# A change to a kernel

A Trainium2 kernel in raw Bass. Each change is traced through the code before it is run; then its result is given, and at the end why.

## The inputs

From the reference program:

~~~python
D_MODEL = 1024
BATCH = 1
SEQ = 256
DEPTH = 2
D_FF = 2816
NORM_EPS = 1e-6
LRU_WIDTH = 512
LRU_HEADS = 8
LRU_HEAD_DIM = LRU_WIDTH // LRU_HEADS
LRU_CONV_WIDTH = 4
LRU_C = 8.0
MLA_HEADS = 8
QK_NOPE_DIM = 64
QK_ROPE_DIM = 32
V_HEAD_DIM = 64
Q_LORA_RANK = 384
KV_LORA_RANK = 256
ROPE_THETA = 10000.0
Q_BLOCK = 128
CONV_CH = 512
CONV_WIDTH = 31
N_BRANCH = 3
IN_A = 2 * LRU_WIDTH
IN_B = Q_LORA_RANK + KV_LORA_RANK + QK_ROPE_DIM
IN_C = 2 * CONV_CH
IN_G = N_BRANCH * D_MODEL
D_IN = IN_A + IN_B + IN_C + IN_G
MAX_POS_OFFSET = 4096
HEAD_DIM = 64
FOX_HEADS = 4
NSA_HEADS = 8
NSA_KV_GROUPS = 2
DIL_HEADS = 4
MIX_WIDTH = (FOX_HEADS + NSA_HEADS + DIL_HEADS) * HEAD_DIM
DIL_PATTERNS = ((128, 1), (512, 4), (2048, 16))
ROPE_THETA_2 = 500000.0
ROPE_DIM = HEAD_DIM // 4
CMP_BLOCK = 32
CMP_STRIDE = 16
CMP_HIDDEN = 4 * HEAD_DIM
SEL_BLOCK = 64
SEL_TOPK = 16
NSA_WINDOW = 512
CONV_WIDTH_2 = 3
RMS_EPS = 1e-6
NEG_INF = -1e30
FORCE_SCORE = 1e9
N_IN = sum(IN_SPLITS)
def setup_inputs(seed=0):
    out = dict(first_inputs(seed))
    for name, value in second_inputs(seed + 1).items():
        if name != "x":
            out[name + "_2"] = value
    return out
def setup_inputs(seed=0):
    import zlib
    import numpy as np
    out = dict(_drawn_inputs(seed))
    spreads = {}
    factors = {'ffn1_norm': 3.328,
     'lru_b_gate': 32.303,
     'q_norm': 8.0,
     'kv_norm': 5.043,
     'conv_ln_g': 2.842,
     'ffn2_norm': 3.959,
     'b_nsa_gate_2': 8.0,
     'cmp_pos_k_2': 4.987,
     'conv_b_2': 4.937,
     'conv_ln_b': 5.925,
     'conv_b_out': 3.657}
    for name, (base, spread) in spreads.items():
        noise = np.random.default_rng([zlib.crc32(name.encode()), seed]).standard_normal(out[name].shape)
        drawn = base * np.exp(spread * noise) if base else spread * noise
        out[name] = __import__('jax').numpy.asarray(drawn.astype(out[name].dtype))
    for name, factor in factors.items():
        out[name] = (out[name] * factor).astype(out[name].dtype)
    return out
~~~

## The kernel

This version passes the check below. Parts that the changes do not touch are left out, as marked.

~~~python
import concourse.bass as bass
from concourse import mybir
from contextlib import ExitStack
import numpy as np
F32 = mybir.dt.float32
F32R = mybir.dt.float32r
I32 = mybir.dt.int32
ACT = mybir.ActivationFunctionType
ALU = mybir.AluOpType
AX = mybir.AxisListType
T = 256
P = 128
D = 1024
KT = D // P
DEPTH = 2
FF = 2816
FT = FF // P
HALF = FT // 2
BLOCK = P * P
RAW_SLOTS = 2
SPLIT_SLOTS = 4
AHEAD = 3
# ... lines 23 to 26 left out
RAW_UNITS1 = 2
# ... lines 28 to 31 left out
FFN_UNITS = [16] * FT + [HALF] * (2 * KT)
UNIT_ORDER1 = ([("pa", i) for i in range(4)]
# ... lines 34 to 37 left out
               + [("O", i) for i in range(5)])
# ... lines 39 to 44 stand in the diff
QKV_HEADS, NOPE, ROPE, VD = 8, 64, 32, 64
MLA_SCALE = (NOPE + ROPE) ** -0.5
CONV_TAPS, LRU_TAPS = 31, 4
def columns(fields):
    at, out = 0, {}
# ... lines 50 to 59 left out
def first_steps():
# ... lines 61 to 73 left out
    for u in range(8):
        s.append(("B", u))
        if u == MU_AFTER:
# ... lines 77 to 89 stand in the diff
    def __init__(self, steps, freer=FREER, fixed=FIXED_BANK):
        self.mark, self.bank, self.freer = {}, {}, {}
        marks = 0
        self.freed_until, main, last, self.before = {"a": 0, "v": 0}, 0, {}, {}
        for kind, i in steps:
# ... lines 95 to 126 left out
        self.marks, self.last = marks, last
class Signal:
    def __init__(self, sem, per, ahead=0):
        self.sem, self.per, self.ahead = sem, per, ahead
# ... lines 131 to 138 left out
    last = {("lr", 0): ("li", 1), ("uq", 0): ("uq", 1), ("uq", 2): ("uq", 3), ("uk", 0): ("uv", 1)}
# ... lines 140 to 154 left out
KC, VC, NQ, KS, KW, FQ, FK, DQ, DK, FGATE = 0, 1, 2, 6, 7, 8, 10, 12, 14, 16
# ... lines 156 to 165 left out
MIX2_BESIDE = {0: [("R", 0), ("f", 8)], 1: [("win", 0), ("va", 0)], 2: [("win", 1), ("va", 1)], 3: [("win", 2), ("f", 4)], 4: [("win", 3)],
               5: [("win", 4), ("f", 5)], 7: [("ca", 0), ("cmp", 0)], 8: [("ca", 1), ("cmp", 1)], 9: [("ct", 0)],
# ... lines 168 to 174 stand in the diff
    values = lambda n: ("W" if n in LAST_OF_TILE else "V", n)
# ... lines 176 to 188 left out
WIN = 2 * 512 + 96
# ... lines 190 to 192 left out
UNITS2 = [8 if u == ("f", 8) else UNIT_BLOCKS2[u[0]] for u in UNIT_ORDER2] + FFN_UNITS
# ... lines 194 to 205 left out
CONST2, NCONST2 = columns([("perm", P), ("dil", 384), ("pick", FOX_HEADS * P), ("cmp_bias", 2 * SLOT), ("cmp_keep", 2 * SLOT),
# ... lines 207 to 212 stand in the diff
    with ExitStack() as ctx:
        def sbuf(name, shape, dt=F32, stack=ctx):
            return stack.enter_context(nc.sbuf_tensor(name, shape, dt))
        raw = sbuf("raw", [P, RAW_SLOTS, 16 * P])
        w_hi = sbuf("w_hi", [P, SPLIT_SLOTS, 16 * P], F32R)
        w_lo = sbuf("w_lo", [P, SPLIT_SLOTS, 16 * P], F32R)
        x = sbuf("x", [P, KT, T])
        h_hi = sbuf("h_hi", [P, KT, T], F32R)
        h_lo = sbuf("h_lo", [P, KT, T], F32R)
        const = sbuf("const", [P, NCONST])
        vec = sbuf("vec", [P, NVEC])
        scr = sbuf("scr", [P, KT, T])
        sq = sbuf("sq", [P, 2, T])
        acc = sbuf("acc", [P, T])
        std = sbuf("std", [P, T])
        rinv = sbuf("rinv", [P, T + 2])
# ... lines 229 to 242 left out
        with ExitStack() as phase:
# ... lines 244 to 250 left out
            conv = sbuf("conv", [P, 4, T], F32, phase)
            derived = sbuf("derived", [P, 64], F32, phase)
            probs1 = sbuf("probs1", [P, 2, 384], F32, phase)
            probs_t1 = sbuf("probs_t1", [P, 2, 384], F32, phase)
# ... lines 255 to 277 stand in the diff
        key_pe = q1[:, 5]
# ... lines 279 to 309 left out
        banks = [ctx.enter_context(nc.psum_tensor(f"bank{b}", [P, 512], F32)) for b in range(8)]
        def col(name, n=0, at=VEC1, rows=slice(0, P)):
            return vec[rows, at[name] + n:at[name] + n + 1]
        def signal(name, per=0, ahead=0):
            return Signal(ctx.enter_context(nc.semaphore(name)), per, ahead)
# ... lines 315 to 326 left out
            def out(self, group):
                return banks[self.g.bank[group]] if group in self.g.bank else None
            def done(self, layer, group, more=0):
                return self.done_sem(layer, self.g.mark[group] + more)
            def bank_free(self, layer, group):
                before = self.g.before[group]
                wrapped = before is None
                before = before or self.g.last[self.g.bank[group]]
                who, n = self.g.freer[before]
                s = self.freed[who]
                return s(layer, n - s.per) if wrapped else s(layer, n)
# ... lines 338 to 349 left out
            def freed_sem(self, group):
                return self.freed[self.g.freer[group][0]].sem
            def taken(self, layer, group, more=0):
                who, n = self.g.freer[group]
                return self.freed[who](layer, n + more)
        work1 = Work("1", layer_steps1())
# ... lines 356 to 373 left out
        n1 = Norms("1", 3, 3)
# ... lines 375 to 382 left out
        rate_ready = signal("rate_ready", 1)
# ... lines 384 to 412 stand in the diff
        m_hi_ready = signal("m_hi_ready", KT)
        m_split = signal("m_split", KT)
        max_ready = signal("max_ready", QKV_HEADS)
# ... lines 416 to 422 stand in the diff
        n2 = Norms("2", 4, 2)
# ... lines 424 to 454 left out
        hid2_made = signal("hid2_made", FT)
# ... lines 456 to 461 stand in the diff
                sp.wait_ge(stream.lo_ready.sem, more + (s - RAW_SLOTS + 1))
            sp.dma_start(raw[:, s % RAW_SLOTS, 0:n], src).then_inc(stream.raw_full[s % RAW_SLOTS].sem, 16)
        def split_hi(act, s, more=0, half=0):
            n, before = stream.units[s] * P, s - SPLIT_SLOTS
            act.wait_ge(stream.raw_full[s % RAW_SLOTS].sem, half * 16 + 16 * (s // RAW_SLOTS + 1))
# ... lines 467 to 473 stand in the diff
                act.wait_ge(stream.raw_full[s % RAW_SLOTS].sem, 16 * (s // RAW_SLOTS + 1))
                act.wait_ge(*work.done_sem(l, mark))
            at = slice(half * half_n, (half + 1) * half_n)
            act.activation(w_hi[:, s % SPLIT_SLOTS, at], raw[:, s % RAW_SLOTS, at],
                           ACT.Copy).then_inc(stream.hi_ready.sem if half else half_hi_ready.sem, 1)
        def split_lo_part(dve, l, s, half):
            half_n = stream.units[s] * P // 2
            at = slice(half * half_n, (half + 1) * half_n)
            if half:
                dve.wait_ge(stream.hi_ready.sem, s + 1)
            else:
                dve.wait_ge(*half_hi_ready(l, 2))
            last = dve.tensor_tensor(w_lo[:, s % SPLIT_SLOTS, at], raw[:, s % RAW_SLOTS, at],
                                     w_hi[:, s % SPLIT_SLOTS, at].bitcast(F32), ALU.subtract)
# ... lines 488 to 495 stand in the diff
            pe.wait_ge(stream.lo_ready.sem, more + (s + 1))
# ... lines 497 to 499 left out
            def until(self, s):
                while self.next <= min(s, self.units - 1):
                    self.one(self.next)
                    self.next += 1
        def product(pe, out, s, block, x_hi, x_lo, start, stop, skip=False):
            hi = w_hi[:, s % SPLIT_SLOTS, block * P:block * P + P]
            lo = w_lo[:, s % SPLIT_SLOTS, block * P:block * P + P]
            pe.matmul(out, hi, x_hi, start=start, stop=False, skip_group_check=skip)
            pe.matmul(out, hi, x_lo, start=False, stop=False, skip_group_check=skip)
            return pe.matmul(out, lo, x_hi, start=False, stop=stop, skip_group_check=skip)
# ... lines 510 to 528 left out
        def by_tiles(pe, work, l, groups, tile_ready, tile_used=None, stat_after=None, stat=None):
            outs = [(work.out(g)[:, half * T:half * T + T], s, half) for g, s in groups for half in range(2)]
            for k in range(KT):
# ... lines 532 to 540 left out
                if tile_used is not None and k < KT - 1:
# ... lines 542 to 547 stand in the diff
            pe.matmul(out, x_hi, hi, start=start, stop=False)
            pe.matmul(out, x_lo, hi, start=False, stop=False)
            return pe.matmul(out, x_hi, lo, start=False, stop=stop)
        def norm_pe(pe, work, nm, l, n, tokens=False):
            pe.wait_ge(*nm.sq_summed(l, KT * n + KT))
            pe.wait_ge(*work.bank_free(l, ("stat", n)))
# ... lines 554 to 570 left out
        def norm_act_root(act, work, nm, l, n, into, width=T, loaded=False):
# ... lines 572 to 577 left out
        def gain1(l, n, t):
            return const[:, bass.ds(t + (CONST["gain1"] + KT * (3 * l + n)), 1)]
# ... lines 580 to 591 left out
        def true_high(act, nm, l, gain, work, last_raw, beside=None):
            for t in range(KT):
                if t == KT // 2 and beside is not None:
                    beside()
                act.wait_ge(*nm.x_scaled(l, t + 1))
                act.wait_ge(*(nm.raw_used(l, t + 1) if t < KT - 1 else work.done(l, last_raw)))
                act.activation(h_hi[:, t], scr[:, t], ACT.Identity, scale=gain(t)).then_inc(nm.true_hi_ready.sem, 1)
# ... lines 599 to 784 left out
        def load_loop(sp, src, at, count, skip=0):
# ... lines 786 to 813 left out
        def softmax_act_exp(act, probs, row, parity, ready, signal_):
# ... lines 815 to 817 left out
            act.activation(probs[:, parity, P:384], probs[:, parity, P:384], ACT.Exp,
                           bias=row[:, 8 * parity + 1:8 * parity + 2],
# ... lines 820 to 830 left out
        def softmax_act_norm(act, probs, row, parity, ready, signal_):
            act.wait_ge(*ready)
            act.activation(probs[:, parity, 0:P], probs[:, parity, 0:P], ACT.Identity,
                           scale=row[:, 8 * parity + 4:8 * parity + 5])
            act.activation(probs[:, parity, P:384], probs[:, parity, P:384], ACT.Identity,
                           scale=row[:, 8 * parity + 5:8 * parity + 6]).then_inc(signal_.sem, 1)
        UNIT_OF = {u: n for n, u in enumerate(UNIT_ORDER1)}
        for u, same in ((("lr", 1), ("lr", 0)), (("li", 0), ("lr", 0)), (("li", 1), ("lr", 0)), (("uq", 1), ("uq", 0)),
                        (("uq", 3), ("uq", 2)), (("uk", 1), ("uk", 0)), (("uv", 0), ("uk", 0)), (("uv", 1), ("uk", 0))):
            UNIT_OF[u] = UNIT_OF[same]
# ... lines 841 to 846 stand in the diff
            weights_ready(pe, at1 + 1)
            by_tiles(pe, work, l, [(("pa", i), at1 + i) for i in range(2)], lambda k: n1.h_ready(l, KT + k + 1), n1.raw_used,
                     3, lambda: norm_pe(pe, work, n1, l, 1))
            weights_ready(pe, at1 + 2)
            by_tiles(pe, work, l, [(("pa", 2), at1 + 2)], lambda k: n1.true_ready(l, k + 1))
            for kind, i in STEPS1[3:]:
# ... lines 853 to 882 left out
                if kind == "V":
                    pe.wait_ge(*work.taken(l, ("T", 2 * i + 1)))
                    pe.wait_ge(*work.bank_free(l, g))
                    if i == 0:
                        pe.wait_ge(*work.taken(l, ("uv", 1)))
                    for e in range(2):
                        h = 2 * i + e
                        last = values_pe(pe, out[64 * e:64 * e + 64, 0:T],
# ... lines 891 to 933 stand in the diff
                    for half, k in order:
# ... lines 935 to 939 left out
        def lam_root_act(act, l):
            act.wait_ge(*lam_ready(l, 1))
            act.activation(derived[:, 28:32], derived[:, 24:28], ACT.Exp, scale=-1.0).then_inc(lam_exp.sem, 1)
        def mixer1_act(act, l, split):
            work, at1 = work1, LAYER1_AT[l] + MIX1_AT
            for kind, i in EVAC1:
# ... lines 946 to 958 stand in the diff
                        t, src = 2 * i + half, out[:, half * T:half * T + T]
# ... lines 960 to 964 left out
                    last.then_inc(work.freed_sem(g), 1)
                    if i == 1:
                        act.preload_act_table_set(SIGMOID)
                    if i == 2:
                        act.wait_ge(*ratio_ready(l, 1))
                        act.activation(r_g[:], r_g[:], ACT.Exp, scale=0.5).then_inc(root_ready.sem, 1)
                elif kind == "stat_lat":
                    split.until(at1 + UNIT_OF["pc", 0] + AHEAD)
                    act.wait_ge(*work.done(l, g))
                    act.activation(lat_acc[:, 0:T], out[:, 0:T], ACT.Ln, scale=1.0 / 384, bias=eps_col)
# ... lines 975 to 986 stand in the diff
                elif kind == "pa":
                    if i < RAW_UNITS1:
                        act.wait_ge(*work.taken(l, g))
                        act.activation(pad_r[:, i, LRU_TAPS - 1:], pad_r[:, i, LRU_TAPS - 1:], ACT.Identity, bias=col("b_pa", i))
                        act.activation(gelu[:, i], gelu[:, i], ACT.Gelu_apprx_tanh, bias=col("b_pa", 4 + i)).then_inc(pa_ready.sem, 1)
                    else:
                        act.wait_ge(*work.done(l, g))
                        act.activation(pad_r[:, i, LRU_TAPS - 1:], out[:, 0:T], ACT.Identity, bias=col("b_pa", i))
                        act.activation(gelu[:, i], out[:, T:2 * T], ACT.Gelu_apprx_tanh,
                                       bias=col("b_pa", 4 + i)).then_inc(work.freed_sem(g), 1)
# ... lines 997 to 1013 left out
                elif kind in ("lr", "li"):
                    act.wait_ge(*work.done(l, g))
                    into, bias = (r_g, "lru_br") if kind == "lr" else (i_g, "lru_bi")
# ... lines 1017 to 1020 left out
                    if g == ("li", 1):
# ... lines 1022 to 1030 left out
                        act.activation(ratio, r_g[:], ACT.Ln, scale=-2.0, bias=tiny_col)
# ... lines 1032 to 1037 stand in the diff
                    act.wait_ge(*work.done(l, g))
# ... lines 1039 to 1047 stand in the diff
                    if n >= 2:
                        act.wait_ge(*merge_step(l, n - 1))
                    last = act.activation(gate[:, i % 2], out[:, 0:T], ACT.Tanh, scale=0.5,
                                          bias=derived[:, BRANCH_VEC[kind] + i:BRANCH_VEC[kind] + i + 1])
                    if kind == "C":
                        act.activation(y_b[:, i % 2], out[:, T:2 * T], ACT.Identity,
# ... lines 1054 to 1062 stand in the diff
                    act.activation(std[:], out[:, 0:T], ACT.Ln, scale=1.0 / 512, bias=eps_col)
                    act.drain().then_inc(work.freed_sem(g), 1)
                    act.activation(std[:], std[:], ACT.Exp, scale=-0.5).then_inc(ln_std.sem, 1)
# ... lines 1066 to 1074 stand in the diff
                elif kind == "O":
# ... lines 1076 to 1106 left out
            yield
# ... lines 1108 to 1114 stand in the diff
                for pair, j in ((pair, j) for pair in range(2) for j in range(CONV_TAPS)):
# ... lines 1116 to 1128 left out
            def low_merged(i):
                dve.wait_ge(*m_hi_ready(l, i + 1))
                dve.tensor_tensor(m_lo[:, i], merged[:, i], m_hi[:, i].bitcast(F32), ALU.subtract).then_inc(m_split.sem, 1)
            def convolve(n):
                for _ in range(n):
                    next(tap, None)
# ... lines 1135 to 1141 stand in the diff
                        lam = vec[:, VEC1["lam"]:VEC1["lam"] + 4]
                        dve.tensor_scalar(derived[:, 36:40], lam, -1.0, None, ALU.mult)
# ... lines 1144 to 1150 stand in the diff
                        dve.drain()
                        dve.tensor_tensor(derived[:, 40:44], derived[:, 40:44], derived[:, 36:40], ALU.add)
# ... lines 1153 to 1161 stand in the diff
                    for j in range(LRU_TAPS):
                        w = col("lru_w", LRU_TAPS * i + j)
                        if j == 0:
                            dve.tensor_scalar(xa[:, i], pad_r[:, i, 0:T], w, col("lru_b", i), ALU.mult, ALU.add)
                        else:
                            dve.drain()
# ... lines 1168 to 1176 stand in the diff
                    dve.tensor_tensor(i_g[:], i_g[:], xa[:], ALU.mult)
# ... lines 1178 to 1184 stand in the diff
                    dve.drain()
                    dve.tensor_tensor(xa[:], xa[:], gelu[:], ALU.mult).then_inc(ya_made.sem, 1)
                elif kind == "stat_lat":
                    split.until(at1 + UNIT_OF["pc", 0] + AHEAD)
                    dve.wait_ge(*lat_std(l, 1))
                    for t in range(5):
                        gain = col("q_norm", t) if t < 3 else col("kv_norm", t - 3)
# ... lines 1192 to 1201 stand in the diff
                                             ALU.add, ALU.mult).then_inc(work.freed_sem(g), 1)
# ... lines 1203 to 1225 left out
                elif kind == "S":
# ... lines 1227 to 1237 stand in the diff
                        dve.wait_ge(*gate_ready(l, i + 1))
# ... lines 1239 to 1245 stand in the diff
                            low_merged(i - 1)
                        dve.wait_ge(*work.taken(l, g))
                        dve.scalar_tensor_tensor(sq[:, i % 2], gate[:, i % 2], 1.0, y_b[:, i % 2], ALU.add, ALU.mult)
                    else:
                        dve.wait_ge(*gate_ready(l, KT + i + 1))
                        dve.scalar_tensor_tensor(sq[:, i % 2], gate[:, i % 2], 1.0, out[:, T:2 * T], ALU.add,
                                                 ALU.mult).then_inc(work.freed_sem(g), 1)
                    dve.drain()
                    dve.tensor_tensor(merged[:, i], merged[:, i], sq[:, i % 2], ALU.add).then_inc(merge_step.sem, 1)
# ... lines 1255 to 1265 stand in the diff
                    dve.drain()
                    dve.tensor_tensor(conv[:], conv[:], std[:].unsqueeze(1).to_broadcast([P, 4, T]),
                                      ALU.subtract).then_inc(centred.sem, 1)
# ... lines 1269 to 1644 left out
            dve.drain().then_inc(work2.freed_sem(("O", i)), 1)
# ... lines 1646 to 1781 left out
        def packed(w, units, at, l, count=1):
# ... lines 1783 to 1785 left out
        block = ctx.enter_context(nc.Block())
# ... lines 1787 to 1837 left out
        def _(act):
# ... lines 1839 to 1847 left out
            for l in range(DEPTH):
                at = LAYER1_AT[l]
                split.until(at + FFN_AHEAD - 1)
                norm_act_root(act, work1, n1, l, 0, rinv)
# ... lines 1852 to 1858 stand in the diff
                split.until(at + FFN1_AT + FFN_AHEAD - 1)
# ... lines 1860 to 1956 left out
        for half in range(2):
# ... lines 1958 to 1965 left out
    pa, pb, pc, pg = np.split(w, [1024, 1696, 2720], axis=1)
    key = np.concatenate([np.zeros((D, 64), w.dtype), pe_swapped(pb[:, 640:672])], axis=1)
    lat = np.concatenate([pb[:, 0:640], key], axis=1)
    uq = i["w_uq"][l].reshape(384, QKV_HEADS, NOPE + ROPE)
    uq = np.concatenate([uq[..., :NOPE], pe_swapped(uq[..., NOPE:])], axis=-1)
    ukv = i["w_ukv"][l].reshape(256, QKV_HEADS, NOPE + VD)
    uk = np.ascontiguousarray(ukv[..., :NOPE]).reshape(256, -1)
    uv = np.ascontiguousarray(ukv[..., NOPE:]).reshape(256, -1)
# ... lines 1974 to 1982 left out
    for kind, n in UNIT_ORDER1:
# ... lines 1984 to 1995 left out
        elif kind in branches:
# ... lines 1997 to 2011 left out
    by = dict(b_pb=cols(np.concatenate([b[1024:1664], kpe])), b_pc=cols(b[1696:2720]), b_pa=cols(b[0:1024]),
              b_gate=cols(b[2720:]), lru_b=cols(i["lru_conv_b"][l]),
              lru_w=i["lru_conv_w"][l].T.reshape(4, P, LRU_TAPS).transpose(1, 0, 2).reshape(P, -1),
              lru_br=cols(np.ascontiguousarray(gb[:, 0:64]).ravel()), lru_bi=cols(np.ascontiguousarray(gb[:, 64:128]).ravel()),
              lam=cols(i["lru_lambda"][l]), q_norm=cols(i["q_norm"][l]), kv_norm=cols(i["kv_norm"][l]),
              dw_w=i["conv_dw_w"][l].T.reshape(4, P, CONV_TAPS).transpose(1, 0, 2).reshape(P, -1),
# ... lines 2018 to 2027 left out
    freq, phase = np.zeros((P, 1)), np.zeros((P, 1))
# ... lines 2029 to 2057 left out
    for kind, n in UNIT_ORDER2:
        if kind == "f":
            out.append(tiles_of(tiles, F_TILES[n]))
        elif kind in ("va", "vb"):
            out.append(unit(tile_blocks((va if kind == "va" else vb)[512 * n:512 * n + 512])))
        elif kind in ("ca", "cmp"):
# ... lines 2064 to 2071 left out
    by = dict(norm1=cols(i["attn_post_norm_2"][l]),
              norm3=cols(i["ffn_post_norm_2"][l]),
              b_forget=np.concatenate([i["b_forget_2"][l], np.zeros(P - FOX_HEADS, np.float32)])[:, None],
              b_nsa=np.tile(i["b_nsa_gate_2"][l][None], (P, 1)), pos_k=pos(i["cmp_pos_k_2"][l]), pos_v=pos(i["cmp_pos_v_2"][l]),
              w2k=tile_blocks(i["cmp_w2_k_2"][l]), w2v=tile_blocks(i["cmp_w2_v_2"][l]),
              conv_w=np.concatenate([cols(i["conv_w_2"][l, tap]) for tap in range(3)], axis=1), conv_b=cols(i["conv_b_2"][l]))
# ... lines 2078 to 2125 left out
~~~

## The check

Each version is built for the chip and then run in the instruction-level simulator with its race detector on. The run must end, and the outputs must be finite and agree with the reference within bounds. A version can fail by a data race, a semaphore race, a deadlock, NaN or inf, wrong values, a read of memory that it has not written, or a refusal by the build. The simulator fills memory that was never written with NaN and refuses most reads of bytes that still belong to an earlier tile.

## Change 1, to the kernel above

~~~diff
--- before.py
+++ after.py
@@ -39,6 +39,7 @@
 UNIT_BLOCKS1 = dict(pa=16, pb=16, lr=8, pc=16, uq=12, uk=16, A=12, B=12, C=12, O=16)
 MIX1_UNITS = [8 if u in (("O", 3), ("O", 4)) else UNIT_BLOCKS1[u[0]] for u in UNIT_ORDER1]
 UNITS1 = FFN_UNITS + MIX1_UNITS + FFN_UNITS
+PARTED1 = [dict(lr=0, uq=0, uk=0, A=8, B=8, C=8).get(u[0], n) for u, n in zip(UNIT_ORDER1, MIX1_UNITS)]
 MIX1_AT = len(FFN_UNITS)
 FFN1_AT = MIX1_AT + len(MIX1_UNITS)
 assert len(UNITS1) % SPLIT_SLOTS == 0
@@ -77,13 +78,18 @@
             s.append(("stat_mu", 0))
         if u == LN_AFTER:
             s.append(("stat_ln", 0))
-    return s + [("C", t) for t in range(8)] + [("O", i) for i in range(5)]
-MU_AFTER, LN_AFTER = 4, 6
+    for t in range(8 + GATES_AHEAD):
+        if t < 8:
+            s.append(("Cg", t))
+        if t >= GATES_AHEAD:
+            s.append(("C", t - GATES_AHEAD))
+    return s + [("O", i) for i in range(5)]
+MU_AFTER, LN_AFTER, GATES_AHEAD = 6, 7, 2
 STEPS1 = first_steps()
-EVAC1 = list(STEPS1)
+EVAC1 = [g for g in STEPS1 if g[0] != "Cg"]
 EVAC1.remove(("stat_lat", 0))
 EVAC1.insert(EVAC1.index(("pc", 0)), ("stat_lat", 0))
-FREER = dict(pb="a", pc="v", pa="a", stat_lat="a", uq="v", uk="a", uv="a", lr="a", li="a", S="v", T="a", V="v",
+FREER = dict(pb="a", pc="v", pa="a", stat_lat="a", uq="v", uk="a", uv="a", lr="a", li="a", S="v", T="a", V="a",
              A="v", C="a", B="v", O="v", stat_mu="v", stat_ln="a", stat="a", up="v", down="v") | {("pa", 0): "v", ("pa", 1): "v"}
 FIXED_BANK = dict(stat_lat=7, stat_mu=7, stat_ln=7, stat=7, T=6, V=7)
 class Groups:
@@ -168,7 +174,7 @@
                10: [("f", 6), ("c2", 0)], 11: [("cum", 0)], 12: [("SC", 0), ("f", 7)], 13: [("cum", 1), ("R", 6)],
                14: [("R", 7), ("TC", 0)], 16: [("J", 0)], 17: [("K", 0)], 18: [("K", 1)], 20: [("J", 1)], 21: [("K", 2)], 23: [("K", 3)],
                25: [("K", 4)], 27: [("K", 5)]}
-NOT_ON_PE = ("win",)
+NOT_ON_PE = ("win", "Cg")
 PROBS2 = 4
 def second_steps():
     s = list(MIX2_FIRST)
@@ -207,6 +213,7 @@
                            ("own", NSA_HEADS)])
 NVEC = max(NVEC1, NVEC2)
 ALL_UNITS = UNITS1 * DEPTH + UNITS2 * DEPTH
+PARTED = (FFN_UNITS + PARTED1 + FFN_UNITS) * DEPTH + UNITS2 * DEPTH
 LAYER1_AT = [l * len(UNITS1) for l in range(DEPTH)]
 LAYER2_AT = [DEPTH * len(UNITS1) + l * len(UNITS2) for l in range(DEPTH)]
 def build(nc, io):
@@ -255,23 +262,17 @@
             row1 = sbuf("row1", [P, 16], F32, phase)
             with ExitStack() as early:
                 lat = sbuf("lat", [P, 5, T], F32, early)
-                lat_hi = sbuf("lat_hi", [P, 5, T], F32R, early)
-                lat_lo = sbuf("lat_lo", [P, 5, T], F32R, early)
-            cv_hi = sbuf("cv_hi", [P, 4, T], F32R, phase)
-            cv_lo = sbuf("cv_lo", [P, 4, T], F32R, phase)
-            o1_hi = sbuf("o1_hi", [P, 4, T], F32R, phase)
-            o1_lo = sbuf("o1_lo", [P, 4, T], F32R, phase)
+                w_lat = sbuf("w_lat", [P, 22 * P], F32, early)
+            o1 = sbuf("o1", [P, 4, T], F32, phase)
+            sbuf("rest", [P, 3, 4, T], F32, phase)
             pad_r = sbuf("pad_r", [P, 4, T + LRU_TAPS - 1], F32, phase)
             gelu = sbuf("gelu", [P, 4, T], F32, phase)
             xa = sbuf("xa", [P, 4, T], F32, phase)
             a_t = sbuf("a_t", [P, 4, T], F32, phase)
             i_g = sbuf("i_g", [P, 4, T], F32, phase)
+            w_whole = sbuf("w_whole", [P, SPLIT_SLOTS * 4 * P], F32, phase)
             with ExitStack() as early:
-                xa_hi = sbuf("xa_hi", [P, 4, T], F32R, early)
-                xa_lo = sbuf("xa_lo", [P, 4, T], F32R, early)
                 r_g = sbuf("r_g", [P, 4, T], F32, early)
-            ya_hi = sbuf("ya_hi", [P, 4, T], F32R, phase)
-            ya_lo = sbuf("ya_lo", [P, 4, T], F32R, phase)
             gate = sbuf("gate", [P, 2, T], F32, phase)
             y_b = sbuf("y_b", [P, 2, T], F32, phase)
         rope_t = a_t[:].rearrange("p (e f) t -> p e (f t)", e=2)
@@ -384,29 +385,23 @@
         pa_ready = signal("pa_ready", RAW_UNITS1)
         lat_std = signal("lat_std", 1)
         lat_normed = signal("lat_normed", 1)
-        lat_hi_ready = signal("lat_hi_ready", 1)
-        lat_split = signal("lat_split", 1)
         key_turned = signal("key_turned", 1)
         key_rope_ready = signal("key_rope_ready", 1)
         q_nope_ready = signal("q_nope_ready", 4)
         q_ready = signal("q_ready", 4)
         sig_ready = signal("sig_ready", 4)
         xa_ready = signal("xa_ready", 1)
-        xa_hi_ready = signal("xa_hi_ready", 1)
-        xa_split = signal("xa_split", 1)
         decay_ready = signal("decay_ready", 1)
         ratio_ready = signal("ratio_ready", 1)
         root_ready = signal("root_ready", 1)
+        root_used = signal("root_used", 1)
         ya_made = signal("ya_made", 1)
-        ya_hi_ready = signal("ya_hi_ready", 1)
-        ya_split = signal("ya_split", 1)
         conv_ready = signal("conv_ready", 1)
         centred = signal("centred", 1)
         centred_sq = signal("centred_sq", 1)
         ln_std = signal("ln_std", 1)
         ln_made = signal("ln_made", 1)
-        cv_hi_ready = signal("cv_hi_ready", 1)
-        cv_split = signal("cv_split", 1)
+        cv_made = signal("cv_made", 1)
         gate_ready = signal("gate_ready", 16)
         merge_step = signal("merge_step", 24)
         x_mixed = signal("x_mixed", KT)
@@ -416,7 +411,6 @@
         exp_ready = signal("exp_ready", QKV_HEADS)
         sums_ready = signal("sums_ready", QKV_HEADS)
         probs_ready = signal("probs_ready", QKV_HEADS)
-        o_hi_ready = signal("o_hi_ready", 4)
         work2 = Work("2", layer_steps2(), FREER2, FIXED_BANK2)
         stream = Stream(ALL_UNITS, [(work1, l, mark) for l in range(DEPTH) for mark in used_marks1(work1.g.mark)]
                         + [(work2, l, mark) for l in range(DEPTH) for mark in used_marks2(work2.g.mark)])
@@ -456,6 +450,20 @@
         silu2_ready = signal("silu2_ready", FT)
         hid2_hi_ready = signal("hid2_hi_ready", FT)
         hid2_ready = signal("hid2_ready", FT)
+        LAT_BLOCKS = 10
+        def unit_kind(s):
+            return UNIT_ORDER1[s % len(UNITS1) - MIX1_AT]
+        def whole_part(s, block, blocks):
+            unit = unit_kind(s)
+            if unit == ("uk", 0):
+                return scr[:].rearrange("p k t -> p (k t)")[:, block * P:(block + blocks) * P]
+            if unit == ("uq", 2) and block >= LAT_BLOCKS:
+                return sq[:, 0, (block - LAT_BLOCKS) * P:(block - LAT_BLOCKS + blocks) * P]
+            if unit[0] == "uq":
+                at = block + (12 if unit[1] else 0)
+                return w_lat[:, at * P:(at + blocks) * P]
+            at = (4 * (s % SPLIT_SLOTS) if PARTED[s] else 0) + block
+            return w_whole[:, at * P:(at + blocks) * P]
         def load_unit(sp, s, src, more=0):
             n = stream.units[s] * P
             if s >= RAW_SLOTS:
@@ -467,7 +475,16 @@
             if before >= 0:
                 work, l, mark = stream.used[before]
                 act.wait_ge(*work.done_sem(l, more + mark))
-            act.activation(w_hi[:, s % SPLIT_SLOTS, 0:n], raw[:, s % RAW_SLOTS, 0:n], ACT.Copy).then_inc(stream.hi_ready.sem, 1)
+            parted = PARTED[s] * P
+            if parted:
+                last = act.activation(w_hi[:, s % SPLIT_SLOTS, 0:parted], raw[:, s % RAW_SLOTS, 0:parted], ACT.Copy)
+            if parted < n:
+                count = (n - parted) // P
+                cut = LAT_BLOCKS if unit_kind(s) == ("uq", 2) else count
+                last = act.activation(whole_part(s, 0, cut), raw[:, s % RAW_SLOTS, parted:parted + cut * P], ACT.Copy)
+                if cut < count:
+                    last = act.activation(whole_part(s, cut, count - cut), raw[:, s % RAW_SLOTS, parted + cut * P:n], ACT.Copy)
+            last.then_inc(stream.hi_ready.sem, 1)
         def split_hi_part(act, s, half):
             n, half_n, (work, l, mark) = stream.units[s] * P, stream.units[s] * P // 2, stream.used[s - SPLIT_SLOTS]
             if half == 0:
@@ -488,8 +505,11 @@
             if half:
                 last.then_inc(stream.lo_ready.sem, 1)
         def split_lo(dve, s, more=0):
-            n = stream.units[s] * P
+            n = PARTED[s] * P
             dve.wait_ge(stream.hi_ready.sem, more + (s + 1))
+            if n == 0:
+                dve.drain().then_inc(stream.lo_ready.sem, 1)
+                return
             dve.tensor_tensor(w_lo[:, s % SPLIT_SLOTS, 0:n], raw[:, s % RAW_SLOTS, 0:n],
                               w_hi[:, s % SPLIT_SLOTS, 0:n].bitcast(F32), ALU.subtract).then_inc(stream.lo_ready.sem, 1)
         def weights_ready(pe, s, more=0):
@@ -542,6 +562,8 @@
                     last.then_inc(tile_used.sem, 1)
                 if k == stat_after:
                     stat()
+        def whole_product(pe, out, s, block, y, start, stop):
+            return pe.matmul(out, whole_part(s, block, 1), y, start=start, stop=stop)
         def tokens_product(pe, out, s, at, width, x_hi, x_lo, start, stop):
             hi = w_hi[:, s % SPLIT_SLOTS, at:at + width]
             lo = w_lo[:, s % SPLIT_SLOTS, at:at + width]
@@ -841,6 +863,7 @@
         BRANCH_VEC = dict(A=0, C=16, B=8)
         O_TILES = [(0, 1), (2, 3), (4, 5), (6,), (7,)]
         LAST_OUTPUTS = ("O", 3), ("O", 4)
+        LAST_GATES = ("C", 6), ("C", 7)
         def mixer1_pe(pe, l):
             work, at1 = work1, LAYER1_AT[l] + MIX1_AT
             work.wait_banks_free(pe, l, [("pa", i) for i in range(3)])
@@ -891,43 +914,45 @@
                                          [v1[:, m, h * VD:(h + 1) * VD] for m in range(2)], probs_t1, e)
                     last.then_inc(work.done_sem.sem, 1)
                     continue
-                weights_ready(pe, s)
-                pe.wait_ge(*work.bank_free(l, g))
+                if kind == "Cg":
+                    weights_ready(pe, at1 + UNIT_OF["C", i])
+                    pe.wait_ge(*work.bank_free(l, ("C", i)))
+                    for k in range(KT):
+                        product(pe, work.out(("C", i))[:, 0:T], at1 + UNIT_OF["C", i], k, h_hi[:, k], h_lo[:, k], k == 0, k == KT - 1)
+                    continue
+                if kind != "C":
+                    weights_ready(pe, s)
+                    pe.wait_ge(*work.bank_free(l, g))
                 if kind in ("pb", "pc", "pa"):
                     for half in range(2):
                         for k in range(KT):
                             last = product(pe, out[:, half * T:half * T + T], s, half * KT + k, h_hi[:, k], h_lo[:, k],
                                            k == 0, k == KT - 1)
                 elif kind == "uq":
-                    pe.wait_ge(*lat_split(l, 1))
+                    pe.wait_ge(*lat_normed(l, 1))
                     for half in range(2):
                         for k in range(3):
-                            last = product(pe, out[:, half * T:half * T + T], s, 6 * (i % 2) + 3 * half + k, lat_hi[:, k],
-                                           lat_lo[:, k], k == 0, k == 2)
+                            last = whole_product(pe, out[:, half * T:half * T + T], s, 6 * (i % 2) + 3 * half + k, lat[:, k], k == 0, k == 2)
                 elif kind == "uk":
                     for half in range(2):
                         for k in range(2):
-                            last = product(pe, out[:, half * T:half * T + T], s, 4 * i + 2 * half + k, lat_hi[:, 3 + k],
-                                           lat_lo[:, 3 + k], k == 0, k == 1)
+                            last = whole_product(pe, out[:, half * T:half * T + T], s, 4 * i + 2 * half + k, lat[:, 3 + k], k == 0, k == 1)
                 elif kind == "uv":
                     for k in range(2):
-                        last = tokens_product(pe, out[:, 0:512], s, 8 * P + 512 * k, 512, lat_hi[:, 3 + k, i * P:(i + 1) * P],
-                                              lat_lo[:, 3 + k, i * P:(i + 1) * P], k == 0, k == 1)
+                        last = pe.matmul(out[:, 0:512], lat[:, 3 + k, i * P:(i + 1) * P], whole_part(s, 8 + 4 * k, 4), start=k == 0, stop=k == 1)
                 elif kind in ("lr", "li"):
-                    pe.wait_ge(*xa_split(l, 1))
+                    pe.wait_ge(*xa_ready(l, 1))
                     for half in range(2):
                         t = 2 * i + half
-                        last = product(pe, out[:, half * T:half * T + T], s, (4 if kind == "li" else 0) + t, xa_hi[:, t],
-                                       xa_lo[:, t], True, True)
+                        last = whole_product(pe, out[:, half * T:half * T + T], s, (4 if kind == "li" else 0) + t, xa[:, t], True, True)
                 elif kind in ("A", "C", "B"):
-                    for k in range(KT):
+                    for k in range(KT if kind != "C" else 0):
                         product(pe, out[:, 0:T], s, k, h_hi[:, k], h_lo[:, k], k == 0, k == KT - 1)
-                    y_hi, y_lo = dict(A=(ya_hi, ya_lo), B=(o1_hi, o1_lo), C=(cv_hi, cv_lo))[kind]
                     if i == 0:
-                        pe.wait_ge(*(ya_split(l, 1) if kind == "A" else cv_split(l, 1) if kind == "C"
-                                     else work.taken(l, ("V", 3))))
+                        pe.wait_ge(*(ya_made(l, 1) if kind == "A" else cv_made(l, 1) if kind == "C" else work.taken(l, ("V", 3))))
                     for k in range(4):
-                        last = product(pe, out[:, T:2 * T], s, KT + k, y_hi[:, k], y_lo[:, k], k == 0, k == 3)
+                        y = dict(A=xa, B=o1, C=conv)[kind][:, k]
+                        last = whole_product(pe, out[:, T:2 * T], s, k, y, k == 0, k == 3)
                 elif kind == "O":
                     halves_, late = range(len(O_TILES[i])), KT - 1 if i == 0 else KT
                     order = [(half, k) for half in halves_ for k in range(late)] + [(half, k) for half in halves_ for k in range(late, KT)]
@@ -946,13 +971,10 @@
                 g = (kind, i)
                 out = work.out(g)
                 late = kind in ("lr", "li", "A", "B")
-                if g in UNIT_OF and not late and g not in LAST_OUTPUTS:
+                if g in UNIT_OF and not late and g not in LAST_OUTPUTS and g not in LAST_GATES:
                     split.until(at1 + UNIT_OF[g] + AHEAD)
                 if g == ("pa", 0):
                     lam_root_act(act, l)
-                if g == ("pb", 0):
-                    act.wait_ge(*xa_ready(l, 1))
-                    act.activation(xa_hi[:], xa[:], ACT.Copy).then_inc(xa_hi_ready.sem, 1)
                 if kind == "pb":
                     act.wait_ge(*work.done(l, g))
                     for half in range(2):
@@ -975,12 +997,10 @@
                     act.activation(lat_acc[:, T:2 * T], out[:, T:2 * T], ACT.Ln, scale=1.0 / 256, bias=eps_col)
                     act.drain().then_inc(work.freed_sem(g), 1)
                     act.activation(lat_acc, lat_acc, ACT.Exp, scale=-0.5).then_inc(lat_std.sem, 1)
-                    act.wait_ge(*lat_normed(l, 1))
-                    act.activation(lat_hi[:], lat[:], ACT.Copy).then_inc(lat_hi_ready.sem, 1)
-                    act.wait_ge(*ya_made(l, 1))
-                    act.activation(ya_hi[:], xa[:], ACT.Copy).then_inc(ya_hi_ready.sem, 1)
                 elif kind == "pc":
                     act.wait_ge(*work.done(l, g))
+                    if i == 0:
+                        act.wait_ge(*root_used(l, 1))
                     if i >= 2:
                         act.wait_ge(*work.taken(l, ("pc", i - 2)))
                     act.activation(gate[:, i % 2], out[:, T:2 * T], ACT.Sigmoid, bias=col("b_pc", 4 + i)).then_inc(sig_ready.sem, 1)
@@ -1032,6 +1052,8 @@
                         act.drain()
                         act.activation(r_g[:], r_g[:], ACT.Ln, scale=-1.0, bias=ones[:, 0:1]).then_inc(decay_ready.sem, 1)
                 elif kind == "S":
+                    if i >= 2:
+                        split.until(at1 + UNIT_OF["A", i - 2] + AHEAD)
                     softmax_act_exp(act, probs1, row1, i % 2, max_ready(l, i + 1), exp_ready)
                     softmax_act_norm(act, probs1, row1, i % 2, sums_ready(l, i + 1), probs_ready)
                 elif kind == "T":
@@ -1039,9 +1061,11 @@
                     if i >= 2:
                         act.wait_ge(*work.done(l, ("V", i // 2 - 1)))
                     act.activation(probs_t1[:, i % 2, :], out[:, 0:384], ACT.Copy).then_inc(work.freed_sem(g), 1)
+                    if i + 2 >= QKV_HEADS:
+                        split.until(at1 + UNIT_OF["A", i] + AHEAD)
                 elif kind == "V":
                     act.wait_ge(*work.done(l, g))
-                    act.activation(o1_hi[:, i], out[:, 0:T], ACT.Copy).then_inc(o_hi_ready.sem, 1)
+                    act.activation(o1[:, i], out[:, 0:T], ACT.Copy).then_inc(work.freed_sem(g), 1)
                 elif kind in ("A", "B", "C"):
                     n = "ABC".index(kind) * KT + i
                     act.wait_ge(*work.done(l, g))
@@ -1054,9 +1078,12 @@
                                        bias=col("b_pw", i)).then_inc(work.freed_sem(g), 1)
                         act.wait_ge(*merge_step(l, n + 1))
                         act.activation(m_hi[:, i], merged[:, i], ACT.Copy).then_inc(m_hi_ready.sem, 1)
+                        if g in LAST_GATES:
+                            split.until(at1 + UNIT_OF[g] + AHEAD)
                     else:
                         last.then_inc(gate_ready.sem, 1)
-                        split.until(at1 + UNIT_OF[g] + AHEAD)
+                        if kind == "B":
+                            split.until(at1 + UNIT_OF[g] + AHEAD)
                 elif kind == "stat_ln":
                     act.preload_act_table_set(LOG_EXP)
                     act.wait_ge(*work.done(l, g))
@@ -1066,9 +1093,8 @@
                     act.preload_act_table_set(SILU)
                     act.wait_ge(*ln_made(l, 1))
                     for t in range(4):
-                        act.activation(conv[:, t], conv[:, t], ACT.Silu, scale=col("ln_g", t), bias=col("ln_b", t))
-                    act.drain()
-                    act.activation(cv_hi[:], conv[:], ACT.Copy).then_inc(cv_hi_ready.sem, 1)
+                        last = act.activation(conv[:, t], conv[:, t], ACT.Silu, scale=col("ln_g", t), bias=col("ln_b", t))
+                    last.then_inc(cv_made.sem, 1)
                 elif kind == "stat_mu":
                     act.wait_ge(*centred(l, 1))
                     act.activation(i_g[:], conv[:], ACT.Square).then_inc(centred_sq.sem, 1)
@@ -1108,7 +1134,7 @@
         def log1p_series(dve, e, out, s, s2):
             for _ in log1p_steps(dve, e, out, s, s2):
                 pass
-        TAPS_AT = dict(pc=4, uq=1, uk=2, uv=2, S=2, A=7, B=12)
+        TAPS_AT = dict(pc=4, uq=0, uk=0, uv=0, S=2, A=7, B=12)
         def mixer1_dve(dve, l, split):
             work, at1 = work1, LAYER1_AT[l] + MIX1_AT
             def taps():
@@ -1135,7 +1161,7 @@
             for kind, i in EVAC1:
                 g = (kind, i)
                 out = work.out(g)
-                if g in UNIT_OF and kind not in ("A", "B") and g not in LAST_OUTPUTS:
+                if g in UNIT_OF and kind not in ("A", "B", "C") and g not in LAST_OUTPUTS:
                     split.until(at1 + UNIT_OF[g] + AHEAD)
                 if kind == "pa":
                     if i == 0:
@@ -1144,7 +1170,13 @@
                         dve.drain()
                         dve.tensor_tensor(derived[:, 24:28], derived[:, 36:40], lam, ALU.max).then_inc(lam_ready.sem, 1)
                         dve.tensor_scalar(derived[:, 0:24], vec[:, VEC1["b_gate"]:VEC1["b_gate"] + 24], 0.5, None, ALU.mult)
-                    if i == 1:
+                    if i == 0:
+                        split.until(at1 + UNIT_OF["pb", 1])
+                        for t in range(RAW_UNITS1):
+                            raw_out = work.out(("pa", t))
+                            dve.wait_ge(*work.done(l, ("pa", t)))
+                            dve.tensor_tensor(pad_r[:, t, LRU_TAPS - 1:], raw_out[:, 0:T], rinv[:, 0:T], ALU.mult)
+                            dve.tensor_tensor(gelu[:, t], raw_out[:, T:2 * T], rinv[:, 0:T], ALU.mult).then_inc(work.freed_sem(("pa", t)), 1)
                         dve.wait_ge(*lam_exp(l, 1))
                         log1p_series(dve, derived[:, 28:32], derived[:, 40:44], derived[:, 44:48], derived[:, 48:52])
                         dve.tensor_scalar(derived[:, 36:40], derived[:, 36:40], 0.0, None, ALU.max)
@@ -1153,9 +1185,6 @@
                         dve.drain()
                         dve.tensor_scalar(derived[:, 32:36], derived[:, 40:44], -8.0, None, ALU.mult).then_inc(rate_ready.sem, 1)
                     if i < RAW_UNITS1:
-                        dve.wait_ge(*work.done(l, g))
-                        dve.tensor_tensor(pad_r[:, i, LRU_TAPS - 1:], out[:, 0:T], rinv[:, 0:T], ALU.mult)
-                        dve.tensor_tensor(gelu[:, i], out[:, T:2 * T], rinv[:, 0:T], ALU.mult).then_inc(work.freed_sem(g), 1)
                         dve.wait_ge(*pa_ready(l, i + 1))
                     else:
                         dve.wait_ge(*work.taken(l, g))
@@ -1168,9 +1197,6 @@
                             last = dve.scalar_tensor_tensor(xa[:, i], pad_r[:, i, j:j + T], w, xa[:, i], ALU.mult, ALU.add)
                     if i == 3:
                         last.then_inc(xa_ready.sem, 1)
-                elif kind == "pb" and i == 0:
-                    dve.wait_ge(*xa_hi_ready(l, 1))
-                    dve.tensor_tensor(xa_lo[:], xa[:], xa_hi[:].bitcast(F32), ALU.subtract).then_inc(xa_split.sem, 1)
                 elif g == ("li", 1):
                     dve.wait_ge(*decay_ready(l, 1))
                     dve.tensor_tensor(r_g[:], ratio, r_g[:], ALU.subtract).then_inc(ratio_ready.sem, 1)
@@ -1178,7 +1204,7 @@
                 elif kind == "pb" and i == 2:
                     dve.drain()
                     dve.wait_ge(*root_ready(l, 1))
-                    dve.tensor_tensor(i_g[:], i_g[:], r_g[:], ALU.mult)
+                    dve.tensor_tensor(i_g[:], i_g[:], r_g[:], ALU.mult).then_inc(root_used.sem, 1)
                     dve.drain()
                     for t in range(4):
                         dve.tensor_tensor_scan(xa[:, t], a_t[:, t], i_g[:, t], 0.0, ALU.mult, ALU.add)
@@ -1192,10 +1218,6 @@
                         r = lat_acc[:, 0:T] if t < 3 else lat_acc[:, T:2 * T]
                         last = dve.scalar_tensor_tensor(lat[:, t], lat[:, t], gain, r, ALU.mult, ALU.mult)
                     last.then_inc(lat_normed.sem, 1)
-                    dve.wait_ge(*lat_hi_ready(l, 1))
-                    dve.tensor_tensor(lat_lo[:], lat[:], lat_hi[:].bitcast(F32), ALU.subtract).then_inc(lat_split.sem, 1)
-                    dve.wait_ge(*ya_hi_ready(l, 1))
-                    dve.tensor_tensor(ya_lo[:], xa[:], ya_hi[:].bitcast(F32), ALU.subtract).then_inc(ya_split.sem, 1)
                 elif kind == "pc":
                     dve.wait_ge(*sig_ready(l, i + 1))
                     dve.scalar_tensor_tensor(glu[:, i, CONV_TAPS - 1:], out[:, 0:T], col("b_pc", i), gate[:, i % 2],
@@ -1227,11 +1249,10 @@
                     if i >= 2:
                         dve.wait_ge(*work.done(l, ("T", i - 2)))
                     softmax_dve_max(dve, work, l, g, MLA_SCALE, causal, probs1, row1, i % 2, max_ready)
+                    if i >= 2:
+                        split.until(at1 + UNIT_OF["A", i - 2] + AHEAD)
                     convolve(TAPS_AT[kind])
                     softmax_dve_sums(dve, row1, i % 2, exp_ready(l, i + 1), sums_ready)
-                elif kind == "V":
-                    dve.wait_ge(*o_hi_ready(l, i + 1))
-                    dve.tensor_tensor(o1_lo[:, i], out[:, 0:T], o1_hi[:, i].bitcast(F32), ALU.subtract).then_inc(work.freed_sem(g), 1)
                 elif kind in ("A", "B", "C"):
                     if kind == "A":
                         convolve(TAPS_AT[kind])
@@ -1239,7 +1260,8 @@
                         dve.scalar_tensor_tensor(merged[:, i], gate[:, i % 2], 1.0, out[:, T:2 * T], ALU.add,
                                                  ALU.mult).then_inc(work.freed_sem(g), 1)
                         dve.drain().then_inc(merge_step.sem, 1)
-                        split.until(at1 + UNIT_OF[g] + AHEAD)
+                        if i + 2 >= QKV_HEADS:
+                            split.until(at1 + UNIT_OF[g] + AHEAD)
                         continue
                     if kind == "C":
                         if i:
@@ -1255,11 +1277,10 @@
                     if kind == "B":
                         split.until(at1 + UNIT_OF[g] + AHEAD)
                         convolve(TAPS_AT[kind] if i < MU_AFTER - 1 else 4 * CONV_TAPS)
-                        if i == KT - 1:
-                            dve.wait_ge(*cv_hi_ready(l, 1))
-                            dve.tensor_tensor(cv_lo[:], conv[:], cv_hi[:].bitcast(F32), ALU.subtract).then_inc(cv_split.sem, 1)
                     if g == ("C", KT - 1):
                         low_merged(KT - 1)
+                    if kind == "C":
+                        split.until(at1 + UNIT_OF[g] + AHEAD)
                 elif kind == "stat_mu":
                     dve.wait_ge(*work.done(l, g))
                     dve.tensor_scalar(std[:], out[:, 0:T], 1.0 / 512, None, ALU.mult).then_inc(work.freed_sem(g), 1)
@@ -1852,7 +1873,9 @@
                 act.preload_act_table_set(SILU)
                 ffn_act(act, l, 0, at, (l, 1), split)
                 norm_act_root(act, work1, n1, l, 1, rinv)
-                true_high(act, n1, l, lambda t: gain1(l, 1, t), work1, ("pa", RAW_UNITS1 - 1))
+                true_high(act, n1, l, lambda t: gain1(l, 1, t), work1, ("pa", RAW_UNITS1 - 1),
+                          lambda: split.until(at + MIX1_AT + UNIT_OF["pb", 0]))
+                split.until(at + MIX1_AT + UNIT_OF["pb", 1])
                 act.wait_ge(*vec_full(l, 16))
                 mixer1_act(act, l, split)
                 act.drain().then_inc(vec_free.sem, 1)
~~~

### Trace

1. The diff in order:
 - `PARTED1`/`PARTED`: how many blocks of a unit still get a hi/lo split.
 - `first_steps`: new `Cg` steps, `MU_AFTER` 6, `LN_AFTER` 7. `EVAC1` drops `Cg`, `FREER` V goes "v" to "a", and `NOT_ON_PE` gains `Cg`.
 - SBUF: hi/lo copies of lat, cv, o1, xa and ya leave; `w_lat`, `o1`, `rest`, `w_whole` enter.
 - Signals: split signals removed; `root_used` and `cv_made` added.
 - `whole_part`, `split_hi`, `split_lo`, `whole_product`: fp32 operands in `w_whole`, `w_lat`, `scr`, `sq`.
 - PE: `Cg` branch and single fp32 products. ACT and DVE: split calls move, raw pa evacuation moves to i == 0, V evacuation is ACT only.
 - `true_high` gets a `beside` call, followed by a split up to pb 1.

2. Space. Old: the first early stack (15360) lies under cv/o1 copies of 16384; the second (12288) under ya copies, `gate` and `y_b` (12288). Total 28672. New: `lat` 5120 + `w_lat` 11264 = 16384, equal to `o1` 4096 + `rest` 12288; then `w_whole` 8192; then `r_g` 4096, equal to `gate` + `y_b`. Total 28672. No growth.

3. Indices. A uq unit has 12 blocks: uq 0 takes `w_lat` 0..11. Unit ("uq", 2) takes 12..21 for its first 10, and blocks 10 and 11 go to `sq[:, 0, 0:256]`. `6 * (i % 2) + 3 * half + k` ends at 11 and never straddles. uk has 16 blocks = 2048 columns = `KT * T` of `scr`; uv reads 8..11 and 12..15. lr takes `w_whole` 0..7. A/B/C take four blocks at 4 * slot, ending at 16. `count` is 12 for uq 2, so `cut` is 10 and the second copy has 2 blocks. FFN and O units, and the second model's, have `parted == n`, so `unit_kind` is not called.

4. Legality. Both operands of each whole product are F32, K is 128, and the widest output is 512 fp32, one bank, which the Trainium skill's PSUM page allows. ACT Copy from F32 to F32 is plain.

5. Could a whole buffer be overwritten while PE reads it? `split_hi` waits `work.done_sem` for unit s-4, and matmuls complete in program order by the Trainium skill's TensorE page. lr's last reader li 1 precedes the units s-4 of A 0 and A 3. `w_whole` of A/B/C follows its slot. `w_lat` and `scr` are next written by other code after uk/uv. `sq` is next written by DVE at B 0, behind `gate_ready` of B, hence behind uq. Uses of `scr` and `sq` in omitted mixer lines cannot be judged.

6. Does a unit without a lo part still publish? `split_lo` waits hi_ready s+1, then drains with an increment on lo_ready. PE waits lo_ready, which implies the ACT copy. The raw slot is also released only after ACT read it. Closed.

7. Direct readers. uq waits `lat_normed`. lr waits `xa_ready`. The scan rewrites `xa` at pb 2 after `root_ready`, reached through ratio_ready, decay_ready and ACT's wait for `done` of li 1, so PE has finished with it. A waits `ya_made`. C waits `cv_made` on the fourth in-place Silu; ACT is FIFO. B waits taken ("V", 3), now ACT's copy into `o1`.
 `o1` lies over `lat`: V's copy follows `done` of V, after uq, uk, uv on PE.

8. `r_g` shares bytes with `gate` and `y_b`. The old chain through lat and ya waits is gone. ACT's pc 0 now does `act.wait_ge(*root_used(l, 1))`, incremented by DVE's `tensor_tensor(i_g[:], i_g[:], r_g[:], ALU.mult)`, its last read of `r_g`. pb 2 precedes pc 0 on DVE and needs nothing from ACT's pc 0. That line closes the race.

9. Freed counts. V increments freed "a" once per group, and the DVE V branch is removed. pa 0 and pa 1 are both freed by DVE, in order, at i == 0. The ACT side waits taken for each, unchanged. `lam_ready` is raised before that block waits for `lam_exp`, and ACT reaches `lam_root_act` without needing more from DVE.

10. Could the early pa block deadlock? ACT at t = 4 of `true_high` splits up to pb 0. If pb 0 is unit 4, that needs done of pa 0 and raw freed by lo of unit 2. pa 0 needs raw h tiles and weights 0 and 1, none from `true_high`. DVE then runs up to pb 1. ACT's hi of pb 1 needs done of unit 1, or 2 if lr stands between. pa 2 needs `true_ready`, all given by loops before that point. No cycle.

11. Gates ahead. PE order: Cg0, Cg1, Cg2, C0, Cg3, C1, ..., Cg7, C5, C6, C7. Units C0..C2 are split at B 5..B 7 (B 7 + 3 = C2) by both engines. C3: ACT before C0's done wait, needing done of B 7; DVE at the end of C0, which needs C0, issued before Cg3. C4: ACT at C1 needs done of C0 and raw freed by lo of C2. C7 is split at C4, and PE needs it after C4. O0 at C5. C6 and C7 split O1 and O2 after their evacuation, needing done of C5 and C6. O3 comes at O 0, needing done of C7. No cycle.

12. Banks of the gates. `bank_free(l, ("C", i))` names the bank's previous group. With 6 and 7 fixed for T and the statistics and 4 and 5 for S, four remain in rotation, so Cg4 waits for C0 to be freed; C0 is issued before it, with Cg3 and C1 between. The projection's `start` clears bits of a finished gate group in the same bank, while data stays. Fine. The group tables and the head of the PE loop for `Cg` are left out.

13. A units. uk splits up to A 2. S i splits A(i-2)+3: S 2 gives A 3, S 7 gives B 0, T 6 and T 7 give B 1 and B 2 on ACT, A 6 and A 7 give them on DVE. ACT's S i needs done of A(i-3) and lo of A(i-1), which DVE does at S(i-2). T's freed increment stands before its split, so V 3 is not held. The exact interleaving is left out, but no printed line closes a loop.

14. Convolution. By B 5 (`MU_AFTER - 1`) DVE has run all the taps, before stat_mu, which follows B 6. `4 * CONV_TAPS` exceeds the steps that remain, and `next(tap, None)` tolerates that.

15. Weighing. No fault follows from printed lines. The riskiest access is pc's sigmoid into the bytes of `r_g`, closed by `root_used`; next come weights in `scr` and `sq`, whose omitted uses leave some doubt. The forecast is a pass.

Verdict before the run: it passes the check (chance of passing: 77 in 100).

### Result

The version passed the check. It also gave the right result on a Trainium2 chip.

## Why change 1 passed

A near version failed with a semaphore race:

~~~text
SemaphoreRace: DVE (I-14197) increments semaphore 163:lo_ready from 50 to 51 and is not ordered after SP (I-144)'s wait for it >= 50, which can be met by DVE (I-14187) (incremented it to 50) and also by this update: on hardware the wait may pass after either.
~~~

From that version to this one:

~~~diff
--- before.py
+++ after.py
@@ -509,5 +509,5 @@
             dve.wait_ge(stream.hi_ready.sem, more + (s + 1))
             if n == 0:
-                dve.sem_inc(stream.lo_ready.sem, 1)
+                dve.drain().then_inc(stream.lo_ready.sem, 1)
                 return
             dve.tensor_tensor(w_lo[:, s % SPLIT_SLOTS, 0:n], raw[:, s % RAW_SLOTS, 0:n],
~~~

The easiest place to break is the new branch in `split_lo` for units with nothing to split. `PARTED1` gives `lr`, `uq` and `uk` zero, so no `tensor_tensor` is left to carry the `lo_ready` increment.

The passing line is `dve.drain().then_inc(stream.lo_ready.sem, 1)`. The near version had `dve.sem_inc(stream.lo_ready.sem, 1)`.

The deciding rule is on the Trainium skill's PSUM page: a sequencer instruction waits only until earlier ones are dispatched, while a drain waits for the engine to go idle. A bare increment can thus overtake the previous unit's subtract, whose own increment comes at completion.

The message names DVE (I-14197), 50 to 51, against SP (I-144)'s wait for 50. By `s - RAW_SLOTS + 1`, that is the load of unit 51 waiting for unit 49's low part; both use raw slot 1. I-14187 is likely unit 49's subtract and I-14197 unit 50's `sem_inc`. If the latter fires first, the count could reach 50 while unit 49 is still read from `raw`, and SP may overwrite it (harm on a chip: not run).

The drain orders every such increment after the earlier one, so each value of `lo_ready` has one meaning.

The trace in hindsight. The forecast was right. Step 6 decided the critical place, but only partly: it saw that `split_lo` "drains with an increment on lo_ready" and did not ask whether that increment stays behind the previous unit's subtract, which is what the drain secures. Step 8 rightly closed the reuse of `r_g` bytes through `root_used`. Steps 5, 10, 12 and 13 rested partly on the left-out unit order, group tables or interleaving; the pass settles those doubts for the simulated schedule, and the separate chip run gave the right result.

To carry over. When a change removes the engine instruction that carried a counting semaphore's increment, check that the replacement is ordered after the increments that a wait counts, or after that wait itself; a sequencer increment does not by itself stay behind earlier engine work on its queue, a drain does.
